# A change to a kernel

A Trainium2 kernel in raw Bass. Each change is traced through the code before it is run; then its result is given, and at the end why.

## The inputs

From the reference program:

~~~python
D_MODEL = 1024
BATCH = 1
SEQ = 512
DEPTH = 1
DEC_BATCH = 8
DEC_SEQ = 1
PAST_LEN = 256
PAGE_SIZE = 128
HEAD_DIM = 64
H_FOX = 8
H_NSA = 8
H_KV = 2
GQA_GROUP = H_NSA // H_KV
W_FOX = H_FOX * HEAD_DIM
W_NSA = H_NSA * HEAD_DIM
W_KV = H_KV * HEAD_DIM
D_FF = 2816
CMP_STRIDE = 16
CMP_LEN = 32
CMP_RATIO = CMP_LEN // CMP_STRIDE
CMP_HIDDEN = HEAD_DIM
SLC_LEN = 64
SLC_TOPN = 16
WINDOW = 512
ROPE_THETA = 10000.0
Q_BLOCK = 128
EPS = 1e-6
NEG = -1e30
FORCE_SCORE = 1e4
N_PAGES = PAST_LEN // PAGE_SIZE
N_POOL = (5 * DEC_BATCH * N_PAGES + 3) // 4
WIN_BUF = min(WINDOW, PAST_LEN)
IN_SPLITS = (W_FOX, W_FOX, W_FOX, H_FOX, W_NSA, 6 * W_KV, 3 * H_NSA)
IN_COLS = W_FOX * 3 + H_FOX + W_NSA + 6 * W_KV + 3 * H_NSA
kernel_name = 'hymba_fox_nsa_macaron_decode_step'
~~~

The reference program's inputs, by name, type and shape:

~~~text
x_prompt: float32 [1, 512, 1024]
x_sample: float32 [8, 1, 1024]
cache_fox_kv: float32 [1, 20, 128, 2, 8, 64]
cache_fox_logf: float32 [1, 20, 128, 8]
cache_nsa_kv: float32 [1, 20, 128, 4, 2, 64]
state_nsa_win_kv: float32 [1, 8, 256, 2, 2, 64]
page_table: int32 [8, 2]
g_ffn1_pre: float32 [1, 1024]
w_ffn1_gate: float32 [1, 1024, 2816]
w_ffn1_up: float32 [1, 1024, 2816]
w_ffn1_down: float32 [1, 2816, 1024]
g_ffn1_post: float32 [1, 1024]
g_mix_pre: float32 [1, 1024]
w_in: float32 [1, 1024, 2848]
b_fox_f: float32 [1, 8]
w_cmpk_1: float32 [1, 2048, 64]
w_cmpk_2: float32 [1, 64, 64]
pe_cmpk: float32 [1, 32, 64]
w_cmpv_1: float32 [1, 2048, 64]
w_cmpv_2: float32 [1, 64, 64]
pe_cmpv: float32 [1, 32, 64]
g_fox_out: float32 [1, 512]
g_nsa_out: float32 [1, 512]
w_out: float32 [1, 1024, 1024]
g_mix_post: float32 [1, 1024]
g_ffn2_pre: float32 [1, 1024]
w_ffn2_gate: float32 [1, 1024, 2816]
w_ffn2_up: float32 [1, 1024, 2816]
w_ffn2_down: float32 [1, 2816, 1024]
g_ffn2_post: float32 [1, 1024]
~~~

## The kernel

This version passes the check below. Parts that the changes do not touch are left out, as marked.

~~~python
from contextlib import ExitStack
import numpy as np
import concourse.bass as bass
from concourse import mybir
F32 = mybir.dt.float32
F32R = mybir.dt.float32r
BF16 = mybir.dt.bfloat16
I32 = mybir.dt.int32
ALU = mybir.AluOpType
ACT = mybir.ActivationFunctionType
AX = mybir.AxisListType
P = 128
D_MODEL, SEQ, DEC, PAST, PAGE = 1024, 512, 8, 256, 128
TOK = SEQ + DEC
HALF = TOK // 2
DH, HF, HN, HKV = 64, 8, 8, 2
D_FF = 2816
CMP_STRIDE, CMP_LEN = 16, 32
THETA, EPS, NEG = 10000.0, 1e-6, -1e30
KT = D_MODEL // P
FT = D_FF // P
QT = SEQ // P
SCALE = DH ** -0.5
GROUPS = (12, 10)
NPG = PAST // PAGE
NPAGE = DEC * NPG
N_POOL = (5 * NPAGE + 3) // 4
NEWK = PAST + 1
N_CMP = (SEQ - CMP_LEN) // CMP_STRIDE + 1
N_CMP_S = (PAST - CMP_LEN) // CMP_STRIDE + 1
XLEN = SEQ + DEC * PAST + CMP_LEN
N_WIN = (XLEN - CMP_LEN) // CMP_STRIDE + 1
KCMP = NEWK + N_CMP_S
ROWS = DEC * HF
KF_SLOTS = 5
HID_FROM, HID_PER_UNIT = 52, 2
TILES = (["fg"] + ["fq"] * 4 + ["fk"] * 4 + ["fv"] * 4
         + ["nq"] * 4 + ["cmpk", "slck", "wink", "cmpv", "slcv", "winv"])
NB1 = 13
NPROJ = len(TILES)
ROPED = ("nq", "cmpk", "slck", "wink")
AUXED = ROPED + ("fg", "fv", "slcv", "winv")
STACKED = ("fq", "nq", "fk", "slck", "wink")
STORED = {5 + n: ("fox", n) for n in range(8)}
STORED.update({17: ("nsa", 0), 20: ("nsa", 1), 18: ("nsa", 2), 21: ("nsa", 3), 19: ("win", 0), 22: ("win", 1)})
CONSTS = [("ident", P), ("ones", P), ("rot", P), ("cos", TOK), ("sin", TOK), ("cmask", P), ("cok", P),
          ("pick", 4 * ROWS), ("is_h", HF), ("is_b", DEC), ("is_kv", HKV), ("eps", 2),
          ("causal", P), ("sel", HF * P)]
GAINS = ["ffn1_pre", "ffn1_post", "mix_pre", "out", "mix_post", "ffn2_pre", "ffn2_post"]
FFN_ITEMS = 2 * FT + 2 * 2 * KT
IT_PROJ = FFN_ITEMS
IT_OUT = IT_PROJ + NPROJ
IT_F2 = IT_OUT + KT
N_ITEMS = IT_F2 + FFN_ITEMS
FFN_STEPS = FFN_ITEMS // 2
def const_columns():
    at, out = 0, {}
    for name, n in CONSTS:
        out[name] = (at, at + n)
        at += n
    return out, at
def ffn_phases():
    out, n, gates = [], 0, 0
    for g, size in enumerate(GROUPS):
        out.append(("gu", g, size, n, gates))
        out.append(("down", g, KT, n + size, gates + size))
        n += size + KT
        gates += size
    return out
def transfers():
    out, k = [], 0
    for f in (1, 2):
        part = []
        for kind, g, size, _, gates in ffn_phases():
            part += [(f"gu{f}", gates + m, 2) if kind == "gu" else (f"down{f}{g}", m, 2) for m in range(size)]
        if f == 1:
            part += [("in", 2 * m, min(2, NPROJ - 2 * m)) for m in range((NPROJ + 1) // 2)]
            part += [("out", 2 * m, 2) for m in range(KT // 2)]
        for name, idx, n in part:
            out.append((name, idx, k, n))
            k += n
    return out
def of_kind(j, kinds):
    return sum(t in kinds for t in TILES[:j])
def unit(v):
    if v < 4 * HF:
        return True, v // 4, 0, v % 4, v // 4
    w = v - 4 * HF
    return False, w // 8, (w // 4) % 2, w % 4, HF + w // 4
def runs_of_pair(t):
    return range(2 * t, 2 * t + 2) if t < 4 else range(HF + 4 * (t - 4), HF + 4 * (t - 3))
class Step:
    def __init__(self, phase, par, m=None, i=None):
        self.kind, self.g, self.size, before, gates = phase
        self.number, self.i, self.par = m, i, par
        self.m = m if i is None else i * 2 + (2 + par)
        self.M = self.m + before
        self.gate = self.m + gates
        self.offset = before + 2 + par
def run_ffn(eng, body):
    for phase in ffn_phases():
        size = phase[2]
        for m in (0, 1):
            body(Step(phase, m, m=m))
        with eng.Fori(0, (size - 4) // 2) as i:
            for par in (0, 1):
                body(Step(phase, par, i=i))
        for m in (size - 2, size - 1):
            body(Step(phase, m % 2, m=m))
def layer_kernel(nc, I, O):
    with ExitStack() as ctx:
        made = {}
        def sem(name):
            if name not in made:
                made[name] = ctx.enter_context(nc.semaphore(name))
            return made[name]
# ... lines 117 to 122 left out
        def since(name, stage, n):
            each, stages = signals[name]
            return n + each * stages.index(stage)
        base = 16640
        room = nc.sbuf_usable_end // 32 * 32 - base - 512
        ctx.enter_context(nc.sbuf_tensor("reserved", [P, room // 4], F32))
        class Region:
            def __init__(self, start, size):
                self.at, self.end = start, start + size
            def put(self, name, shape, dt):
                here = self.at
                size = int(np.prod(shape[1:])) * (2 if dt == BF16 else 4)
                self.at += -(-size // 32) * 32
                assert self.at <= self.end, (name, self.at, self.end)
                return nc.alloc_sbuf_tensor_at(name, shape, dt, offset=here)
# ... lines 138 to 141 left out
        C = fixed.put("consts", [P, kept], F32)
# ... lines 143 to 146 left out
        selb = fixed.put("selb", [P, HF * P], BF16)
        cumb = fixed.put("cumb", [P, SEQ], BF16)
        row_max = fixed.put("row_max", [P, 96], F32)
        row_sum = fixed.put("row_sum", [P, 96], F32)
# ... lines 151 to 159 left out
        H = dense.put("H", [P, KT, TOK], F32)
        xh0 = dense.at
        XH = dense.put("XH", [P, KT, TOK], F32R)
        xl0 = dense.at
        XL = dense.put("XL", [P, KT, TOK], F32R)
        w_at = dense.at
        RAW = dense.put("RAW", [P, 2, 2, KT * P], F32)
        WH = dense.put("WH", [P, 2, KT * P], F32R)
        WL = dense.put("WL", [P, 2, KT * P], F32R)
        a0, asize = dense.end, base + room - dense.end
        ffn = Region(a0, asize)
        UH = ffn.put("UH", [P, GROUPS[0], TOK], F32R)
        UL = ffn.put("UL", [P, GROUPS[0], TOK], F32R)
        Y = ffn.put("Y", [P, KT, TOK], F32)
        GT = ffn.put("GT", [P, 2, TOK], F32)
        UT = ffn.put("UT", [P, 2, TOK], F32)
        ST = ffn.put("ST", [P, 2, TOK], F32)
        HT = ffn.put("HT", [P, 2, TOK], F32)
        SQ = ffn.put("SQ", [P, 2, TOK], F32)
        ACC = ffn.put("ACC", [P, TOK], F32)
        att = Region(a0, asize)
        OT = att.put("OT", [P, 8, TOK], F32)
        q0 = att.at
        QST = att.put("QST", [P, 8, 2, SEQ], F32R)
        k0 = att.at
        KST = att.put("KST", [P, 8, SEQ], F32R)
        v0 = att.at
        VT = att.put("VT", [P, QT, 512], F32)
        p0 = att.at
        PTS = att.put("PTS", [P, 2, QT, SEQ], F32)
        t0 = att.at
        TR = att.put("TR", [P, 4, TOK], F32)
        r0 = att.at
        PR = att.put("PR", [P, 4, SEQ], F32)
        att.at = r0 + 4 * tile_b
        v_new = att.put("v_new", [DEC, 768], F32)
        HID = [att.put("HIDK", [P, N_WIN], F32), att.put("HIDV", [P, N_WIN], F32)]
        W2 = att.put("W2", [P, 2, P], F32)
        rope = Region(r0, 4 * tile_b)
        RO = rope.put("RO", [P, 2, TOK], F32)
        RC = rope.put("RC", [P, TOK], F32)
        RS = rope.put("RS", [P, TOK], F32)
        fgr = Region(p0, 16384)
        LF = [fgr.put(f"LF{i}", [P, TOK], F32) for i in range(5)]
# ... lines 204 to 208 left out
        X = [stage.put("XK", [P, XLEN], F32), stage.put("XV", [P, XLEN], F32)]
        QBF = stage.put("QBF", [P, 4, DEC * ROWS], F32)
        QBN = stage.put("QBN", [P, DEC * ROWS], F32)
        KF = Region(w_at, 2 * XLEN * 4).put("KF", [P, KF_SLOTS, 4, NEWK], F32)
        cs = Region(k0, 16384)
        SCT = cs.put("SCT", [P, 2, SEQ], F32)
        SCM = cs.put("SCM", [P, QT, HN, 32], F32)
        PC = cs.put("PC", [P, QT, HN, 32], F32)
        PCT = cs.put("PCT", [P, 2, SEQ], F32)
# ... lines 218 to 220 left out
        KCS = cv.put("KCS", [P, 2, P], F32R)
        VCZ = cv.put("VCZ", [P, 4, P], F32)
# ... lines 223 to 225 left out
        VF = [nc.alloc_sbuf_tensor_at("VF0", [P, 8, 512], F32, offset=xh0),
              nc.alloc_sbuf_tensor_at("VF1", [P, 8, 512], F32, offset=xl0)]
        dq = Region(q0, 32768)
        PZ = [None, None, dq.put("PZW", [P, NPG, DEC * ROWS], F32)]
        SC = [None, None, dq.put("SW", [ROWS, NEWK], F32)]
        dk = Region(k0, 16384)
        KW = dk.put("KW", [P, DEC, NEWK], F32)
        PZ[1] = dk.put("PZS", [P, NPG, DEC * ROWS], F32)
        OS = dk.put("OS", [ROWS, 2, DH], F32)
        dp = Region(p0, 16384)
        KD = dp.put("KD", [P, DEC, KCMP], F32)
        PZ[0] = dp.put("PZF", [P, NPG, DEC * ROWS], F32)
        LFS = dp.put("LFS", [ROWS, NEWK], F32)
        CUMS = dp.put("CUMS", [ROWS, NEWK], F32)
        EN = dp.put("EN", [ROWS, HKV, DH], F32)
        VW = nc.alloc_sbuf_tensor_at("VW", [P, NPAGE, P], F32, offset=t0)
        VS = nc.alloc_sbuf_tensor_at("VS", [P, NPAGE, P], F32, offset=r0)
# ... lines 243 to 245 left out
        EF = dv.put("EF", [ROWS, HF, DH], F32)
        PN = dv.put("PN", [ROWS, 3, DEC], F32)
        PNT = dv.put("PNT", [DEC, 3, ROWS], F32)
        PCX = dv.put("PCX", [ROWS, DEC, 16], F32)
        PCZ = dv.put("PCZ", [P, ROWS], F32)
        GB = dv.put("GB", [ROWS, 4, DEC], F32)
# ... lines 252 to 256 left out
        OR = on.put("OR", [P, 2, TOK], F32)
        OACC = on.put("OACC", [P, 2, TOK], F32)
        osq = Region(r0, 4 * tile_b)
        OSQ = osq.put("OSQ", [P, 3, TOK], F32)
        ps = ctx.enter_context(nc.psum_tensor("ps", [P, 8, 512], F32))
        def const(name):
            a, b = cc[name]
            return C[:, a:b]
        ident, ones = const("ident"), const("ones")
        cos, sin = const("cos"), const("sin")
        def gain(name, t):
            n = KT * GAINS.index(name) + t
            return gains[:, n:n + 1]
        def halves(slot):
            return ps[:, 2 * slot:2 * slot + 2, 0:HALF]
        def two(ap):
            return ap.rearrange("p (a n) -> p a n", a=2)
        def row(t, n):
            if isinstance(n, int):
                return t[:, n, :]
            return t[:, bass.ds(n, 1), :].rearrange("p a n -> p (a n)")
        def view(ap, start, dims):
            return bass.AP(ap.tensor, ap.offset + start, [list(ap.ap[0])] + dims)
        dmas = transfers()
        where = {}
        for d, (_, _, k, n) in enumerate(dmas):
            for j in range(n):
                where[k + j] = (d, j)
        D_F = (0, len(dmas) - FFN_STEPS)
        IT_F = (0, IT_F2)
        def item_width(k):
            if IT_PROJ <= k < IT_F2:
                return KT * P
            M = (k if k < IT_PROJ else k - IT_F2) // 2
            for kind, g, size, before, _ in ffn_phases():
                if before <= M < before + size:
                    return (KT if kind == "gu" else GROUPS[g] // 2) * P
# ... lines 294 to 296 left out
        def raw_behind(f, s, e):
            d = D_F[f] + 1 + s.offset
            return d % 2, s.i * 16 + 16 * (d // 2 + 1), e
        def splitter(eng, part):
            def write(k, par, slot, count, j, width):
                if not isinstance(k, int) or k >= 2:
                    eng.wait_ge(used, k - 1)
                if part == "hi":
                    eng.wait_ge(w_raw[slot], count)
                    nc.scalar.copy(WH[:, par, 0:width], RAW[:, slot, j, 0:width]).then_inc(w_hi, 1)
                else:
                    eng.wait_ge(w_hi, k + 1)
                    nc.vector.tensor_tensor(WL[:, par, 0:width], RAW[:, slot, j, 0:width],
                                            WH[:, par, 0:width], ALU.subtract).then_inc(w_lo, 1)
            def item(k):
                if k < N_ITEMS:
                    d, j = where[k]
                    write(k, k % 2, d % 2, 16 * (d // 2 + 1), j, item_width(k))
            def behind(f, s, e):
                if s.number is not None:
                    item(IT_F[f] + 2 * s.M + 2 + e)
                    return
                slot, count, j = raw_behind(f, s, e)
                width = (KT if s.kind == "gu" else GROUPS[s.g] // 2) * P
                write(s.M * 2 + (IT_F[f] + 2 + e), (IT_F[f] + e) % 2, slot, count, j, width)
            return item, behind
        def stored_sem(j):
            name, n = STORED[j]
            if name == "nsa" and n < 2:
                return f"nsa{n}_stored"
            return f"r_stored{of_kind(j, ROPED) % 2}" if TILES[j] in ROPED else f"t_stored{j % 4}"
        def stored_count(j):
            return 16 * (1 + sum(stored_sem(i) == stored_sem(j) for i in STORED if i < j))
        POST = {"a": "ffn1_post", "b": "mix_post", "c": "ffn2_post"}
        def score_bank(v):
            return v % 4 if unit(v)[0] else (v - 4 * HF) % 3
        def turn_out(eng, copy, w, name):
            _, _, _, i, run = unit(w)
            eng.wait_ge(sem("att_turned"), w + 1)
            if run >= 2:
                eng.wait_ge(sem("att_pv"), run - 1)
            copy(PTS[:, run % 2, 0:i + 1, P * i:P * i + P],
                 ps[:, 4 + w % 2, 0:P * (i + 1)].rearrange("p (a n) -> p a n", n=P)).then_inc(sem(name), 1)
        block = ctx.enter_context(nc.Block())
        @block.sync
        def _(sp):
            def source(name, idx, n):
                if name in ("in", "out"):
                    return I["w_" + name][idx:idx + n].rearrange("i p n -> p i n")
                return I["w_" + name][bass.ds(idx, 1)].rearrange("a p i n -> p (a i) n")
            def stream(first, count):
                for d in range(first, first + count):
                    name, idx, k, n = dmas[d]
                    if d >= 2:
                        done = dmas[d - 2][2] + dmas[d - 2][3]
                        sp.wait_ge(w_hi, done)
                        sp.wait_ge(w_lo, done)
                    width = I["w_" + name].shape[-1]
                    sp.dma_start(RAW[:, d % 2, 0:n, 0:width], source(name, idx, n)).then_inc(w_raw[d % 2], 16)
# ... lines 356 to 380 left out
            sp.dma_start(O["win_old"], I["win_old"]).then_inc(sem("old_stored"), 16)
            stream_ffn(0, True)
            n_in = (NPROJ + 1) // 2
            mid = FFN_STEPS
# ... lines 385 to 403 left out
            def fox_keys(b):
                for h in range(NPG):
                    sp.dma_start(KF[:, b % KF_SLOTS, :, h * PAGE:(h + 1) * PAGE],
                                 I["fox_k"][bass.ds(page[b * NPG + h], 1)].rearrange("a p t n -> p (a t) n")
                                 ).then_inc(sem(f"kf_in{b % KF_SLOTS}"), 16)
# ... lines 409 to 445 left out
        def _(act):
            split, split_behind = splitter(act, "hi")
            def finished(s, t, par, number):
                if number is None or number >= 2:
                    act.wait_ge(sem("acc"), since("acc", s, t - 1))
                nc.scalar.activation(SQ[:, par, :], row(Y, t), ACT.Square).then_inc(sem("ysq"), 1)
                act.wait_ge(sem("ysq"), since("ysq", s, t + 1))
                g = KT * GAINS.index(POST[s])
                col = gains[:, bass.ds(t + g, 1)] if number is None else gains[:, t + g:t + g + 1]
                nc.scalar.activation(row(Y, t), row(Y, t), ACT.Copy, scale=col).then_inc(sem("yg"), 1)
            def rstd(s, kind, factor, dst, done):
                act.wait_ge(sem(kind), since(kind, s, 1))
                e = 1 if factor == 4 else 0
                nc.scalar.activation(two(ST[:, 0, :]), halves(2), ACT.Ln, scale=factor / D_MODEL,
                                     bias=const("eps")[:, e:e + 1]).then_inc(sem(kind + "_ln"), 1)
                act.wait_ge(sem(kind + "_ln"), since(kind + "_ln", s, 1))
                nc.scalar.activation(dst, ST[:, 0, :], ACT.Exp, scale=-0.5).then_inc(sem(done), 1)
            def operands(s, name, arrived):
                for t in range(KT):
                    arrived(t)
                    nc.scalar.activation(XH[:, t, :], H[:, t, :], ACT.Copy, scale=gain(name, t)).then_inc(
                        sem("xhi"), 1)
                    nc.scalar.activation(Y[:, t, :], H[:, t, :], ACT.Square).then_inc(sem("hsq"), 1)
                rstd(s, "hss", 1, R1[:, :], "rstd")
            def after(s, name):
                rstd(s, "yss", 4 if s in "ac" else 1, GT[:, 0, :], "yrstd")
                if name is None:
                    return
                operands(s, name, lambda t: act.wait_ge(sem("mixed"), since("mixed", s, t + 1)))
            def ffn(f, s):
                def body(st):
                    split_behind(f, st, 0)
                    if st.kind == "gu":
                        act.wait_ge(sem("evac"), since("evac", f, st.M * 2 + 1))
                        if st.number is None or st.gate >= 2:
                            act.wait_ge(sem("hid"), since("hid", f, st.gate - 1))
                        nc.scalar.activation(ST[:, st.par, :], GT[:, st.par, :], ACT.Silu).then_inc(
                            sem("silu"), 1)
                    split_behind(f, st, 1)
                    if st.kind == "gu":
                        act.wait_ge(sem("hid"), since("hid", f, st.gate + 1))
                        nc.scalar.copy(row(UH, st.m), HT[:, st.par, :]).then_inc(sem("hid_hi"), 1)
                    elif st.g == 1:
                        act.wait_ge(sem("evac"), since("evac", f, st.M * 2 + 2))
                        finished(s, st.m, st.par, st.number)
                run_ffn(act, body)
            act.wait_ge(sem("gains_in"), 16)
            split(0)
            def arrived(t):
                act.wait_ge(sem(f"x_in{t // 2}"), 16)
                if t == 3:
                    split(1)
                if t == 7:
                    act.wait_ge(sem("consts_in"), 16)
# ... lines 500 to 521 left out
            def store(j):
                if j in STORED:
                    name, n = STORED[j]
                    src = RO[:, of_kind(j, ROPED) % 2, :] if TILES[j] in ROPED else TR[:, j % 4, :]
                    act.dma_start(O[name][n], src).then_inc(sem(stored_sem(j)), 16)
            def late_part(j):
# ... lines 528 to 532 left out
                elif kind in AUXED:
                    act.wait_ge(sem("turned"), of_kind(j, AUXED) + 1)
                    turned = ps[:, 4, :].rearrange("p (a n) -> p a n", a=QT)
                    if kind == "fg":
                        nc.scalar.activation(gates[:, :, :], turned[:, :, 0:24], ACT.Sigmoid)
                        act.wait_ge(sem("new_cleared"), 1)
                        nc.scalar.activation(fg_new[0:24, :], TR[0:24, 0, SEQ:TOK], ACT.Sigmoid).then_inc(
                            sem("turned_out"), 1)
# ... lines 541 to 545 left out
            def softplus():
                act.wait_ge(sem("lf_abs"), 1)
                nc.scalar.activation(LF[2][32:40, :], LF[1][32:40, :], ACT.Exp, scale=-1.0).then_inc(
                    sem("lf_exp"), 1)
                act.wait_ge(sem("lf_exp"), 1)
                nc.scalar.activation(LF[3][32:40, :], LF[2][32:40, :], ACT.Ln,
                                     bias=ones[32:40, 0:1]).then_inc(sem("lf_ln"), 1)
            def forget_out():
                act.wait_ge(sem("lf_done"), 1)
                act.dma_start(O["logf"], LF[4][32:40, :]).then_inc(sem("lf_stored"), 16)
                act.wait_ge(sem("new_cleared"), 1)
                nc.scalar.copy(fg_new[32:40, :], LF[4][32:40, SEQ:TOK]).then_inc(sem("lf_new"), 1)
            def project(j0, j1):
# ... lines 559 to 573 left out
            def pair_out(t):
                act.wait_ge(sem("att_pv"), runs_of_pair(t)[-1] + 1)
                nc.scalar.copy(OT[:, t, 0:SEQ], ps[:, 6 + t % 2, :]).then_inc(sem("att_out"), 1)
            def attention(u0, u1, pairs):
                pairs = list(pairs)
                for v in range(u0, u1 + 3):
                    if v < u1:
                        W = P * (unit(v)[3] + 1)
# ... lines 582 to 648 left out
                act.wait_ge(sem("oss"), g + 1)
                nc.scalar.activation(two(OR[:, g, :]), halves(2 + g), ACT.Ln, scale=1.0 / 512,
                                     bias=const("eps")[:, 0:1]).then_inc(sem("oss_ln"), 1)
                act.wait_ge(sem("oss_ln"), g + 1)
# ... lines 653 to 668 left out
        def _(dve):
            split, split_behind = splitter(dve, "lo")
            chain = [0]
            def link(ins):
                chain[0] += 1
                ins.then_inc(sem("dve_chain"), 1)
                dve.wait_ge(sem("dve_chain"), chain[0])
            def low(s, name, t):
                dve.wait_ge(sem("xhi"), since("xhi", s, t + 1))
                src = OT if s == "o" else H
                nc.vector.scalar_tensor_tensor(out=XL[:, t, :], in0=src[:, t, :], scalar=gain(name, t),
                                               in1=XH[:, t, :], op0=ALU.mult, op1=ALU.subtract).then_inc(
                    sem("xlo"), 1)
            def token_rstd(s):
                dve.wait_ge(sem("hsq"), since("hsq", s, KT))
                for n in (4, 2):
                    link(nc.vector.tensor_tensor(Y[:, 0:n, :], Y[:, 0:n, :], Y[:, n:2 * n, :], ALU.add))
                nc.vector.tensor_tensor(Y[:, 0, :], Y[:, 0, :], Y[:, 1, :], ALU.add).then_inc(
                    sem("hacc"), 1)
                dve.wait_ge(sem("rstd"), since("rstd", s, 1))
# ... lines 689 to 701 left out
            def ffn(f, s):
                def body(st):
                    k = st.M * 2 + IT_F[f]
                    if st.kind == "gu":
                        dve.wait_ge(used, k + 1)
                        nc.vector.tensor_tensor(two(GT[:, st.par, :]), halves(0), two(R1[:, :]),
                                                ALU.mult).then_inc(sem("evac"), 1)
                        split_behind(f, st, 0)
                        dve.wait_ge(used, k + 2)
                        nc.vector.tensor_tensor(two(UT[:, st.par, :]), halves(1), two(R1[:, :]),
                                                ALU.mult).then_inc(sem("evac"), 1)
                        split_behind(f, st, 1)
                        dve.wait_ge(sem("silu"), since("silu", f, st.gate + 1))
                        dve.wait_ge(sem("evac"), since("evac", f, st.M * 2 + 2))
                        if st.number is None or st.gate >= 2:
                            dve.wait_ge(sem("hid_lo"), since("hid_lo", f, st.gate - 1))
                        nc.vector.tensor_tensor(HT[:, st.par, :], ST[:, st.par, :], UT[:, st.par, :],
                                                ALU.mult).then_inc(sem("hid"), 1)
                        return
                    split_behind(f, st, 0)
                    dve.wait_ge(used, k + 2)
                    if st.g == 0:
                        nc.vector.tensor_copy(two(row(Y, st.m)), halves(st.par)).then_inc(sem("evac"), 2)
                    else:
                        nc.vector.tensor_tensor(two(row(Y, st.m)), two(row(Y, st.m)), halves(st.par),
                                                ALU.add).then_inc(sem("evac"), 2)
                    split_behind(f, st, 1)
                run_ffn(dve, body)
# ... lines 730 to 771 left out
            def forget_arguments():
                r = slice(32, 32 + HF)
                bias = gains[r, KT * len(GAINS):KT * len(GAINS) + 1]
                link(nc.vector.tensor_scalar(LF[0][r, :], TR[r, 0, :], bias, None, ALU.add))
                nc.vector.scalar_tensor_tensor(out=LF[1][r, :], in0=LF[0][r, :], scalar=-1.0, in1=LF[0][r, :],
                                               op0=ALU.mult, op1=ALU.max).then_inc(sem("lf_abs"), 1)
            def forget_gates():
                r = slice(32, 32 + HF)
                dve.wait_ge(sem("lf_ln"), 1)
                nc.vector.scalar_tensor_tensor(out=LF[4][r, :], in0=LF[0][r, :], scalar=0.0, in1=LF[3][r, :],
                                               op0=ALU.min, op1=ALU.subtract).then_inc(sem("lf_done"), 1)
            def forget_sums(step):
# ... lines 784 to 788 left out
                elif step == 1:
                    link(nc.vector.tensor_copy(cum_hi[r, :], LF[1][r, 0:SEQ]))
                    dve.wait_ge(sem("new_cleared"), 1)
                    nc.vector.tensor_copy(cumb[0:HF, :], LF[1][r, 0:SEQ])
                elif step == 2:
                    link(nc.vector.tensor_tensor(LF[2][r, 0:SEQ], LF[1][r, 0:SEQ], cum_hi[r, :], ALU.subtract))
                    link(nc.vector.tensor_copy(cumb[r, :], LF[2][r, 0:SEQ]))
                else:
                    link(nc.vector.tensor_tensor(LF[3][r, 0:SEQ], LF[2][r, 0:SEQ], cumb[r, :], ALU.subtract))
                    nc.vector.tensor_copy(cumb[64:64 + HF, :], LF[3][r, 0:SEQ]).then_inc(sem("cum_ready"), 1)
            def cast_constants():
                dve.wait_ge(sem("late_in"), 16)
                nc.vector.tensor_copy(identb[:, :], ident)
                nc.vector.tensor_copy(causalb[:, :], late[:, 0:P])
                nc.vector.tensor_copy(selb[:, :], late[:, P:P + HF * P]).then_inc(sem("bf_ready"), 1)
# ... lines 804 to 835 left out
            def attention(u0, u1):
                for v in range(u0, u1 + 3):
                    if v < u1:
                        W = P * (unit(v)[3] + 1)
                        dve.wait_ge(sem("att_scored"), v + 1)
                        nc.vector.reduce_max(row_max[:, v:v + 1], ps[:, score_bank(v), 0:W], AX.X,
                                             negate=True).then_inc(sem("att_max"), 1)
                    u = v - 1
                    if u0 <= u < u1:
# ... lines 845 to 884 left out
            def by_tile(name):
                return view(const(name), 0, [[32, QT], [0, HN], [1, 32]])
            def by_row(t):
                return view(t[:, :, :], 0, [[HN, QT], [1, HN], [0, 32]])
# ... lines 889 to 924 left out
            link(nc.vector.tensor_tensor(SC[0][:, :], ps[0:ROWS, 0, 0:NEWK], CUMS[:, :], ALU.subtract))
            nc.vector.reduce_max(dmax[:, 0:1], SC[0][:, :], AX.X, negate=True).then_inc(sem("d_max"), 1)
            for n, bank, a, b in ((1, 2, 0, NEWK), (3, 2, NEWK, KCMP), (2, 3, 0, NEWK)):
                dve.wait_ge(sem("d_scored"), bank - 1)
                nc.vector.reduce_max(dmax[:, n:n + 1], ps[0:ROWS, bank, a:b], AX.X, negate=True).then_inc(
                    sem("d_max"), 1)
            for n, (buf, a, b) in enumerate(((0, 0, NEWK), (1, 0, NEWK), (2, 0, NEWK), (1, NEWK, KCMP))):
# ... lines 932 to 989 left out
        def _(pool):
            nc.gpsimd.memset(fg_new[:, :], 0.0)
            nc.gpsimd.memset(cumb[:, :], 0.0).then_inc(sem("new_cleared"), 1)
            def accumulate(s, t, par, number):
                if number == KT - 1:
                    return
                pool.wait_ge(sem("ysq"), since("ysq", s, t + 1))
                if number == 0:
                    nc.gpsimd.tensor_copy(ACC[:, :], SQ[:, 0, :]).then_inc(sem("acc"), 1)
                    return
                pool.wait_ge(sem("acc"), since("acc", s, t))
                nc.gpsimd.tensor_tensor(ACC[:, :], ACC[:, :], SQ[:, par, :], ALU.add).then_inc(
                    sem("acc"), 1)
            def ffn(f, s):
                def body(st):
                    if st.kind == "gu":
                        pool.wait_ge(sem("hid_hi"), since("hid_hi", f, st.gate + 1))
                        nc.gpsimd.tensor_tensor(row(UL, st.m), HT[:, st.par, :], row(UH, st.m),
                                                ALU.subtract).then_inc(sem("hid_lo"), 1)
                    elif st.g == 1:
                        accumulate(s, st.m, st.par, st.number)
                run_ffn(pool, body)
            def after(s):
                for t in range(KT):
                    pool.wait_ge(sem("normed"), since("normed", s, t + 1))
                    nc.gpsimd.tensor_tensor(H[:, t, :], H[:, t, :], UT[:, t % 2, :], ALU.add).then_inc(
                        sem("mixed"), 1)
            def project(j0, j1):
                for j in range(j0, j1):
                    if TILES[j] in ROPED:
                        r = of_kind(j, ROPED)
                        pool.wait_ge(sem("projected"), j + 1)
                        if r >= 1:
                            pool.wait_ge(sem("roped"), r)
                        nc.gpsimd.tensor_tensor(RC[:, :], TR[:, j % 4, :], cos, ALU.mult).then_inc(
                            sem("rope_cos"), 1)
            def attention(u0, u1):
                for u in range(u0, u1):
                    fox, h, br, i, _ = unit(u)
                    W = P * (i + 1)
                    pool.wait_ge(sem("att_inv"), u + 1)
                    if fox:
                        nc.gpsimd.tensor_scalar(PR[:, u % 4, 0:W], PR[:, u % 4, 0:W], row_inv[:, u:u + 1], None,
                                                ALU.mult).then_inc(sem("att_scaled"), 1)
                    else:
                        c = 3 * h + 1 + br
                        nc.gpsimd.tensor_scalar(PR[:, u % 4, 0:W], PR[:, u % 4, 0:W], row_inv[:, u:u + 1],
                                                gates[:, i, c:c + 1], ALU.mult, ALU.mult).then_inc(
                            sem("att_scaled"), 1)
            ffn(0, "a")
            after("a")
            attention(0, 4 * HF)
            project(NB1, NPROJ)
            pool.wait_ge(used, IT_OUT)
            nc.gpsimd.memset(QBF[:, :, :], 0.0)
            nc.gpsimd.memset(QBN[:, :], 0.0).then_inc(sem("qb_cleared"), 1)
            attention(4 * HF, 96)
            pool.wait_ge(sem("att_pv"), HF + 2 * HN)
            nc.gpsimd.memset(KCS[:, :, :].bitcast(F32), 0.0).then_inc(sem("kc_cleared"), 1)
            nc.gpsimd.memset(VCZ[:, :, :], 0.0).then_inc(sem("vc_cleared"), 1)
            nc.gpsimd.memset(PZ[0][:, :, :], 0.0).then_inc(sem("pz_cleared0"), 1)
            pool.wait_ge(sem("cmp_scored"), HN)
            nc.gpsimd.memset(PZ[2][:, :, :], 0.0).then_inc(sem("pz_cleared2"), 1)
            pool.wait_ge(sem("cmp_pv"), 4)
            nc.gpsimd.memset(PZ[1][:, :, :], 0.0).then_inc(sem("pz_cleared1"), 1)
            for t in range(KT):
                accumulate("b", t, t % 2, t)
            after("b")
            ffn(1, "c")
            after("c")
        @block.tensor
        def _(pe):
            def ready(k):
                pe.wait_ge(w_hi, k + 1)
                pe.wait_ge(w_lo, k + 1)
            def products(par, n, xh, xl, slot, first=True, last=True, kt0=0, arrived=None):
                for kt in range(n):
                    if arrived:
                        arrived(kt)
                    cols = slice(kt * P, kt * P + P)
                    for p, (w, x) in enumerate(((WH, xh), (WH, xl), (WL, xh))):
                        for half in (0, 1):
                            q = nc.tensor.matmul(ps[:, 2 * slot + half, 0:HALF], w[:, par, cols],
                                                 x[:, kt0 + kt, half * HALF:(half + 1) * HALF],
                                                 start=first and kt == 0 and p == 0,
                                                 stop=last and kt == n - 1 and p == 2)
                q.then_inc(used, 1)
            def all_partitions(src, slot, start=True, stop=True):
                for half in (0, 1):
                    q = nc.tensor.matmul(ps[:, 2 * slot + half, 0:HALF], ones,
                                         src[:, half * HALF:(half + 1) * HALF], start=start, stop=stop)
                return q
            def token_squares(s):
                if s == "0":
                    pe.wait_ge(sem("consts_in"), 16)
                pe.wait_ge(sem("hacc"), since("hacc", s, 1))
                all_partitions(Y[:, 0, :], 2).then_inc(sem("hss"), 1)
            def output_squares(s):
                pe.wait_ge(sem("acc"), since("acc", s, KT - 1))
                all_partitions(ACC[:, :], 2, stop=False)
                pe.wait_ge(sem("ysq"), since("ysq", s, KT))
                all_partitions(SQ[:, (KT - 1) % 2, :], 2, start=False).then_inc(sem("yss"), 1)
            def ffn(f, before, s):
                def body(st):
                    k = st.M * 2 + IT_F[f]
                    known = st.number
                    if st.kind == "gu":
                        first = known == 0 and st.g == 0
                        ready(k)
                        if not first:
                            pe.wait_ge(sem("evac"), since("evac", f, st.M * 2 - (2 if known == 0 else 1)))
                        arrived = (lambda kt: pe.wait_ge(sem("xlo"), since("xlo", before, kt + 1))) if first else None
                        products(IT_F[f] % 2, KT, XH, XL, 0, arrived=arrived)
                        ready(k + 1)
                        if not first:
                            pe.wait_ge(sem("evac"), since("evac", f, st.M * 2))
                        products((IT_F[f] + 1) % 2, KT, XH, XL, 1)
                        if first:
                            token_squares(before)
                        return
                    n = GROUPS[st.g] // 2
                    if known == 0:
                        pe.wait_ge(sem("evac"), since("evac", f, st.M * 2 - 1))
                    else:
                        pe.wait_ge(sem("evac"), since("evac", f, st.M * 2 - 2))
                    hidden = sum(GROUPS[:st.g])
                    for e in (0, 1):
                        arrived = None
                        if known == 0:
                            arrived = lambda kt, e=e: pe.wait_ge(sem("hid_lo"), since("hid_lo", f, hidden + e * n + kt + 1))
                        ready(k + e)
                        products((IT_F[f] + e) % 2, n, UH, UL, st.par, first=e == 0, last=e == 1, kt0=e * n,
                                 arrived=arrived)
                run_ffn(pe, body)
                output_squares(s)
            ffn(0, "0", "a")
            def turn(j):
                kind = TILES[j]
                if kind not in AUXED:
                    return
                src = TR[:, j % 4, :]
                pe.wait_ge(sem("projected"), j + 1)
                if kind in ROPED:
                    if of_kind(j, ROPED):
                        pe.wait_ge(sem("rope_sin"), of_kind(j, ROPED))
                    for half in (0, 1):
                        q = nc.tensor.matmul(ps[:, 6 + half, 0:HALF], const("rot"),
                                             src[:, half * HALF:(half + 1) * HALF], start=True, stop=True)
                    q.then_inc(sem("turned"), 1)
                    return
                n = of_kind(j, ("fg", "fv", "slcv", "winv"))
                if n:
                    pe.wait_ge(sem("turned_out"), n)
                if kind != "fg":
                    nc.tensor.transpose(ps[0:DEC, 5, 0:P], src[:, SEQ:TOK], ident)
                for i in range(QT):
                    q = nc.tensor.transpose(ps[:, 4, i * P:i * P + P], src[:, i * P:i * P + P], ident)
                q.then_inc(sem("turned"), 1)
            def project(j0, j1):
                for j in range(j0, j1):
                    ready(IT_PROJ + j)
                    if j >= 2:
                        pe.wait_ge(sem("projected"), j - 1)
                    arrived = (lambda kt: pe.wait_ge(sem("xlo"), since("xlo", "a", kt + 1))) if j == 0 else None
                    products((IT_PROJ + j) % 2, KT, XH, XL, j % 2, arrived=arrived)
                    if j == 1:
                        token_squares("a")
                    if j > j0:
                        turn(j - 1)
                turn(j1 - 1)
            def scores(v):
                fox, h, br, i, _ = unit(v)
                W = P * (i + 1)
                n = max(W, 2 * P)
                k = h if fox else 2 * br + h // 4
                banks = 4 if fox else 3
                if v >= banks:
                    pe.wait_ge(sem("att_exp"), v - banks + 1)
                bank = ps[:, score_bank(v), :]
                for part in (0, 1):
                    nc.tensor.matmul(bank[:, 0:n], QST[:, h, part, i * P:i * P + P], KST[:, k, 0:n],
                                     start=part == 0, stop=False, skip_group_check=True)
                if fox:
                    nc.tensor.matmul(bank[:, 0:W], selb[:, h * P:h * P + P], cumb[:, 0:W],
                                     start=False, stop=False, skip_group_check=True)
                nc.tensor.matmul(bank[:, W - P:W], identb[:, :], causalb[:, :], start=False, stop=True,
                                 skip_group_check=True).then_inc(sem("att_scored"), 1)
            def turn_p(w):
                i = unit(w)[3]
                pe.wait_ge(sem("att_scaled"), w + 1)
                if w >= 2:
                    pe.wait_ge(sem("att_odd_out" if w % 2 else "att_even_out"), w // 2)
                for kb in range(i + 1):
                    q = nc.tensor.transpose(ps[:, 4 + w % 2, kb * P:kb * P + P],
                                            PR[:, w % 4, kb * P:kb * P + P], ident)
                q.then_inc(sem("att_turned"), 1)
            def weigh(run, kb):
# ... lines 1187 to 1194 left out
                q = nc.tensor.matmul(ps[64 * j:64 * j + 64, 6 + t % 2, kb * P:SEQ], VT[:, kb, c:c + DH],
                                     PTS[:, run % 2, kb, kb * P:SEQ], start=kb == 0 and br == 0,
                                     stop=kb == QT - 1 and (fox or br == 1), skip_group_check=True)
                if kb == QT - 1:
                    q.then_inc(sem("att_pv"), 1)
            def windows(step):
                for k in range(step * HID_PER_UNIT, (step + 1) * HID_PER_UNIT):
                    n, j = k // CMP_LEN, k % CMP_LEN
                    if j == 0:
                        pe.wait_ge(sem(f"cmp_in{n}"), 16 * (3 + NPAGE))
                        if n:
                            pe.wait_ge(sem("hid_out"), 1)
                    q = nc.tensor.matmul(ps[:, 3, 0:N_WIN], W1[n][:, j, :],
                                         view(X[n][:, :], j, [[CMP_STRIDE, N_WIN]]),
                                         start=j == 0, stop=j == CMP_LEN - 1)
                    if j == CMP_LEN - 1:
                        q.then_inc(sem("cmp_hid"), 1)
# ... lines 1212 to 1240 left out
            nc.tensor.matmul(ps[:, 0, 0:N_WIN - 1], W2[:, 0, :], HID[0][:, 0:N_WIN - 1],
                             start=True, stop=True).then_inc(sem("cmp_kv"), 1)
            pe.wait_ge(sem("cmp_gelu"), 2)
            nc.tensor.matmul(ps[0:32, 1, 0:P], HID[1][:, 0:32], W2[:, 1, :],
                             start=True, stop=True).then_inc(sem("cmp_kv"), 1)
            nc.tensor.matmul(ps[:, 2, 0:P], HID[1][:, 32:160], W2[:, 1, :],
                             start=True, stop=True).then_inc(sem("cmp_kv"), 1)
            pe.wait_ge(sem("kc_lo"), 2)
            pe.wait_ge(sem("kc_new"), 1)
# ... lines 1250 to 1279 left out
            for t in range(4):
                pe.wait_ge(sem("cmp_pct"), t // 2 + 1)
                nc.tensor.matmul(ps[:, 1 + t, :], VCZ[:, t, :], PCT[:, t // 2, :], start=True, stop=True).then_inc(
                    sem("cmp_pv"), 1)
            pe.wait_ge(sem("o_cmp"), 4)
            pe.wait_ge(sem("lf_new"), 1)
            for c in range(4):
                q = nc.tensor.matmul(ps[0:ROWS, 1, c * DEC:(c + 1) * DEC],
                                     const("pick")[0:64, c * ROWS:(c + 1) * ROWS], fg_new[0:64, :],
                                     start=True, stop=True)
            q.then_inc(sem("d_picked"), 1)
            pe.wait_ge(sem("kd_in"), 16 * NPAGE)
            pe.wait_ge(sem("kd_new"), 1)
            for b in range(DEC):
                q = nc.tensor.matmul(ps[0:ROWS, 2, 0:KCMP], QBN[:, b * ROWS:(b + 1) * ROWS], KD[:, b, :],
                                     start=b == 0, stop=b == DEC - 1)
            q.then_inc(sem("d_scored"), 1)
            pe.wait_ge(sem("kw_in"), 16)
            pe.wait_ge(sem("kw_new"), 1)
            for b in range(DEC):
                q = nc.tensor.matmul(ps[0:ROWS, 3, 0:NEWK], QBN[:, b * ROWS:(b + 1) * ROWS], KW[:, b, :],
                                     start=b == 0, stop=b == DEC - 1)
            q.then_inc(sem("d_scored"), 1)
            for n in range(3):
                pe.wait_ge(sem("d_p"), n + 1)
                if n == 2:
                    pe.wait_ge(sem("d_pz"), 1)
                for g in range(NPG):
                    q = nc.tensor.transpose(ps[:, 4 + n % 2, g * ROWS:(g + 1) * ROWS],
                                            SC[n][:, g * PAGE:(g + 1) * PAGE], ident[0:ROWS, 0:ROWS])
                q.then_inc(sem("d_turned"), 1)
            pe.wait_ge(sem("d_pn"), 1)
            for n in range(3):
                nc.tensor.transpose(ps[0:DEC, 7, n * ROWS:(n + 1) * ROWS], PN[:, n, :], ident[0:ROWS, 0:ROWS])
            nc.tensor.transpose(ps[:, 6, 0:ROWS], PCX[:, :, :].rearrange("p b n -> p (b n)"),
                                ident[0:ROWS, 0:ROWS]).then_inc(sem("d_new_turned"), 1)
            pe.wait_ge(sem("d_pz"), 1)
            pe.wait_ge(sem("d_pnt"), 1)
            pe.wait_ge(sem("vf_in"), 16 * NPAGE)
            for g in range(NPAGE):
                nc.tensor.matmul(ps[0:ROWS, 1, :], PZ[0][:, g % NPG, (g // NPG) * ROWS:(g // NPG + 1) * ROWS],
                                 VF[g // 8][:, g % 8, :], start=g == 0, stop=False)
            nc.tensor.matmul(ps[0:ROWS, 1, :], PNT[:, 0, :], v_new[:, 0:512], start=False,
                             stop=True).then_inc(sem("d_pv"), 1)
            pe.wait_ge(sem("d_pz"), 3)
            pe.wait_ge(sem("vs_in"), 16 * NPAGE)
            pe.wait_ge(sem("vw_in"), 16)
            for n, V in ((1, VS), (2, VW)):
                for g in range(NPAGE):
                    nc.tensor.matmul(ps[0:ROWS, 0, 0:P],
                                     PZ[n][:, g % NPG, (g // NPG) * ROWS:(g // NPG + 1) * ROWS],
                                     V[:, g, :], start=n == 1 and g == 0, stop=False)
                nc.tensor.matmul(ps[0:ROWS, 0, 0:P], PNT[:, n, :], v_new[:, 384 + n * P:512 + n * P],
                                 start=False, stop=False)
            nc.tensor.matmul(ps[0:ROWS, 0, 0:P], PCZ[:, :], vc_new[:, :], start=False, stop=True).then_inc(
                sem("d_pv"), 1)
            pe.wait_ge(sem("d_o"), 1)
            for g in (0, 1):
                nc.tensor.transpose(ps[0:DH, 4 + g, 0:ROWS], OS[:, g, :],
                                    ident[0:ROWS, 0:ROWS]).then_inc(sem("d_ot"), 1)
            pe.wait_ge(sem("o_all"), 2)
            for g in (0, 1):
                pe.wait_ge(sem("oacc"), 3 * g + 3)
                all_partitions(OACC[:, g, :], 2 + g).then_inc(sem("oss"), 1)
            for t in range(KT):
                ready(IT_OUT + t)
                if t >= 2:
                    pe.wait_ge(sem("ydone_b"), t - 1)
                arrived = (lambda kt: pe.wait_ge(sem("xlo"), since("xlo", "o", kt + 1))) if t == 0 else None
                products((IT_OUT + t) % 2, KT, XH, XL, t % 2, arrived=arrived)
            output_squares("b")
            ffn(1, "b", "c")
def positions():
    inv = (np.float32(THETA) ** (-np.arange(DH // 2, dtype=np.float32) / np.float32(DH // 2))).astype(np.float32)
    pos = np.concatenate([np.arange(SEQ), np.full(DEC, PAST)]).astype(np.float32)
    ang = np.tile(inv, P // (DH // 2))[:, None] * pos[None, :]
    rot = np.zeros((P, P), np.float32)
    for m in range(P):
        low = m % DH < DH // 2
        rot[m + (DH // 2 if low else -(DH // 2)), m] = -1.0 if low else 1.0
    return np.cos(ang).astype(np.float32), np.sin(ang).astype(np.float32), rot
def constants():
    cc, n = const_columns()
    out = np.zeros((P, n), np.float32)
    cos, sin, rot = positions()
    p = np.arange(P)
    query = (np.arange(QT)[None, :, None] * P + p[:, None, None])
    end = np.arange(32)[None, None, :] * CMP_STRIDE + CMP_LEN - 1
    ok = ((end <= query) & (np.arange(32) < N_CMP)[None, None, :]).astype(np.float32).reshape(P, QT * 32)
    pick = np.zeros((P, 4, DEC, HF), np.float32)
    sel = np.zeros((P, HF, P), np.float32)
    for h in range(HF):
        for c in range(3):
            pick[3 * h + c, c, :, h] = 1.0
        pick[32 + h, 3, :, h] = 1.0
        for part in range(3):
            sel[32 * part + h, h, :] = -1.0
    values = {
        "ident": np.eye(P), "ones": np.ones((P, P)), "rot": rot, "cos": cos, "sin": sin,
        "cmask": np.where(ok > 0, 0.0, NEG), "cok": ok, "pick": pick.reshape(P, -1),
        "is_h": (p % HF)[:, None] == np.arange(HF), "is_b": (p // HF)[:, None] == np.arange(DEC),
        "is_kv": ((p % HF) // (HN // HKV))[:, None] == np.arange(HKV),
        "eps": np.tile([EPS, 4 * EPS], (P, 1)),
        "causal": np.where(p[None, :] <= p[:, None], 0.0, NEG), "sel": sel.reshape(P, -1)}
    for name, (a, b) in cc.items():
        out[:, a:b] = values[name]
    return out
def lay_out(x):
    def get(name):
        return np.asarray(x[name])
    def items(w):
        k, n = w.shape
        return w.reshape(k // P, P, n // P, P).transpose(2, 1, 0, 3)
    out = {"consts": constants()}
    tokens = np.concatenate([get("x_prompt")[0], get("x_sample")[:, 0]], axis=0)
    out["x"] = tokens.T.reshape(KT, P, TOK).transpose(1, 0, 2)
    cols = [get("g_" + n)[0].reshape(KT, P).T for n in ("ffn1_pre", "ffn1_post", "mix_pre")]
    cols.append(np.concatenate([get("g_fox_out")[0], get("g_nsa_out")[0]]).reshape(KT, P).T)
    cols += [get("g_" + n)[0].reshape(KT, P).T for n in ("mix_post", "ffn2_pre", "ffn2_post")]
    bias = np.zeros((P, 1), np.float32)
    bias[32:32 + HF, 0] = get("b_fox_f")[0]
    out["gains"] = np.concatenate(cols + [bias], axis=1)
    for f in (1, 2):
        gu = np.stack([items(get(f"w_ffn{f}_gate")[0]), items(get(f"w_ffn{f}_up")[0])], axis=2)
# ... lines 1404 to 1443 left out
OUTPUTS = {"y": (P, KT, TOK), "fox": (8, P, TOK), "logf": (HF, TOK), "nsa": (4, P, TOK), "win": (2, P, TOK),
           "win_old": (DEC * PAST, 2 * P)}
def kernel(**inputs):
# ... lines 1447 to 1450 left out
    I = {n: nc.dram_tensor(f"in_{n}", a.shape, mybir.dt.from_np(a.dtype), kind="ExternalInput").ap()
         for n, a in arrays.items()}
    O = {n: nc.dram_tensor(f"out_{n}", s, F32, kind="ExternalOutput").ap() for n, s in OUTPUTS.items()}
# ... lines 1454 to 1463 left out
    def prompt(a):
        return np.ascontiguousarray(a[None, None, :SEQ])
    def sample(a):
        return np.ascontiguousarray(a[None, SEQ:, None])
# ... lines 1468 to 1471 left out
~~~

## The check

Each version is built for the chip and then run in the instruction-level simulator with its race detector on. The run must end, and the outputs must be finite and agree with the reference within bounds. A version can fail by a data race, a semaphore race, a deadlock, NaN or inf, wrong values, a read of memory that it has not written, or a refusal by the build. The simulator fills memory that was never written with NaN and refuses most reads of bytes that still belong to an earlier tile. The race detector takes semaphore waits and drains, with what follows from them, as order. Queue order serves between TensorE's matmuls and transposes, except in the row-tile case below; on another engine it does not order a compute instruction's write after an earlier compute instruction's read, whatever the distance. It also counts as data races, when nothing orders them, two engines on one PSUM bank and 32-partition quadrant, reads included; two matmuls from different row tiles of one tiling mode into one bank and quadrant; and two Pool instructions in which different Q7 cores both read or both write the same 16 partitions, the cores being counted from each operand's start partition. A wait on an engine's compute instruction covers its earlier compute instructions. Most reads of SBUF or PSUM bytes last written under another tensor's name are refused, padding included.

## Change 1, to the kernel above

~~~diff
--- before.py
+++ after.py
@@ -32,6 +32,7 @@
 N_WIN = (XLEN - CMP_LEN) // CMP_STRIDE + 1
 KCMP = NEWK + N_CMP_S
 ROWS = DEC * HF
+WARM = (34, 28, 20)
 KF_SLOTS = 5
 HID_FROM, HID_PER_UNIT = 52, 2
 TILES = (["fg"] + ["fq"] * 4 + ["fk"] * 4 + ["fv"] * 4
@@ -1079,6 +1080,9 @@
                     q = nc.tensor.matmul(ps[:, 2 * slot + half, 0:HALF], ones,
                                          src[:, half * HALF:(half + 1) * HALF], start=start, stop=stop)
                 return q
+            def keep_warm(count, bank=7):
+                for _ in range(count):
+                    nc.tensor.matmul(ps[:, bank, :], cumb[:, 0:P], cumb[:, :], start=True, stop=True)
             def token_squares(s):
                 if s == "0":
                     pe.wait_ge(sem("consts_in"), 16)
@@ -1122,7 +1126,10 @@
                                  arrived=arrived)
                 run_ffn(pe, body)
                 output_squares(s)
+            pe.wait_ge(sem("new_cleared"), 1)
+            keep_warm(WARM[0])
             ffn(0, "0", "a")
+            keep_warm(WARM[1])
             def turn(j):
                 kind = TILES[j]
                 if kind not in AUXED:
@@ -1341,6 +1348,7 @@
             for g in (0, 1):
                 pe.wait_ge(sem("oacc"), 3 * g + 3)
                 all_partitions(OACC[:, g, :], 2 + g).then_inc(sem("oss"), 1)
+            keep_warm(WARM[2], bank=0)
             for t in range(KT):
                 ready(IT_OUT + t)
                 if t >= 2:
@@ -1348,6 +1356,7 @@
                 arrived = (lambda kt: pe.wait_ge(sem("xlo"), since("xlo", "o", kt + 1))) if t == 0 else None
                 products((IT_OUT + t) % 2, KT, XH, XL, t % 2, arrived=arrived)
             output_squares("b")
+            keep_warm(WARM[1])
             ffn(1, "b", "c")
 def positions():
     inv = (np.float32(THETA) ** (-np.arange(DH // 2, dtype=np.float32) / np.float32(DH // 2))).astype(np.float32)
~~~

### Trace

1. The diff, hunk by hunk.
 - `WARM = (34, 28, 20)` is a new module tuple.
 - `keep_warm(count, bank=7)` is a new PE helper. It reads `cumb[:, 0:P]` and `cumb[:, :]` and writes `ps[:, bank, :]`, with no semaphore.
 - Before `ffn(0, "0", "a")`: a wait for `new_cleared` >= 1, then 34 matmuls into bank 7. After it: 28 into bank 7.
 - After the two `oss` sums: 20 into bank 0.
 - After `output_squares("b")`: 28 into bank 7.

2. Are the operands legal? `cumb` is `[P, SEQ]` BF16. The stationary slice is 128x128 and the moving operand 128x512. The output is 512 fp32, exactly one 2 KiB bank. The Trainium skill's PSUM page allows one bank per matmul and has a `first_mm` matmul clear the written bits of that whole bank. Each matmul has start and stop true, so it is a complete group and adds to nothing. `scores` already feeds `cumb` to PE as a moving operand. The names are in scope.

3. Who writes `cumb` before the first read? Pool runs `memset(cumb[:, :], 0.0).then_inc(sem("new_cleared"), 1)` as its second instruction, behind no wait. PE waits for 1 and the increment happens once, so the 128x512 zeros are complete and no cycle can form. The other printed waits on `new_cleared` also ask for 1 and remain met.

4. Can the second burst's reads of `cumb` race with DVE's `nc.vector.tensor_copy(cumb[0:HF, :], LF[1][r, 0:SEQ])`? That write derives from `LF[0]`, computed from `TR[r, 0, :]`, the evacuated projection of item j=0. That projection's `q.then_inc(used, 1)` follows all 28 matmuls in PE order. Its evacuation must await that product, and a wait on an engine's compute instruction covers its earlier compute instructions. The evacuation lines of `project` and part of `forget_sums` are left out, but this data dependence shows in `forget_arguments`. The burst's reads precede the write.

5. Bank 7 in the first two bursts. At the start nothing has touched PSUM. In `ffn`, `products` uses slots 0 and 1, banks 0 to 3, and `output_squares` uses slot 2, banks 4 and 5. ACT's `rstd` reads `halves(2)`, banks 4 and 5, possibly while the second burst runs, which is a different bank. The next writer of bank 7 is PE itself: `turn` writes `ps[:, 6 + half, 0:HALF]` with start true, and its readers follow `turned`. Queue order serves between these full-array matmuls.

6. Third burst, bank 0: is a reader still active? The last use is `ps[0:ROWS, 0, 0:P]`, ending with the `PCZ` matmul and `d_pv` = 2. Its result goes into `OS`, and PE waits `d_o` >= 1 before transposing both `OS[:, 0, :]` and `OS[:, 1, :]`. Those outputs then pass `o_all` >= 2 and `oacc` >= 6. The consuming lines are left out, but both halves of `OS` must exist at `d_o`, so bank 0 has been read by then. DVE's earlier read for `SC[0]` precedes `d_p`, which PE also waited for. Meanwhile ACT reads `halves(2 + g)`, banks 4 to 7; bank 0 is not among them, whereas bank 7 would have collided for g=1.

7. Values left in bank 0: by now `cumb` holds finite forget sums in partitions 0-7, 32-39 and 64-71, zeros elsewhere. Could they leak into the output projection? `products` at t=0 has `start=first and kt == 0 and p == 0`, so columns 0 to 259 are overwritten, and `halves(0)` reads only `0:HALF`. Closed. The RAW on `cumb` is older: `scores` already consumed the finished sums behind `cum_ready`'s chain, whose wait on PE is in left-out lines; the values themselves fed attention outputs awaited since.

8. Fourth burst, bank 7. Its last reader is ACT's Ln on `halves(3)` for g=1. That result goes into `OR`, from which operand tiles 4 to 7 are made; `low("o", ...)` waits `xhi`, and PE at t=0 waits `xlo` through kt=7 before finishing. So PE is past that read before `output_squares("b")`. Concurrently ACT's `after("b")` reads banks 4 and 5, and the `ydone_b` readers use banks 0 to 3. The earlier `ps[0:DEC, 7, ...]` read closed at `d_pnt`.

9. Do PE semaphore counts move? No added matmul increments anything, so `used`, `hss` and `yss` keep their values. The bursts sit outside `Fori`, so no loop count changes either.

10. Weighing: no fault was found. The riskiest access is the third burst's early write of bank 0, closed by `pe.wait_ge(sem("d_o"), 1)` with the later `o_all` and `oacc` waits. Next is the WAR on `cumb`, closed by item j=0's `used` increment. The forecast is that the version passes.

Verdict before the run: it passes the check (chance of passing: 94 in 100).

### Result

The version passed the check.

## Why change 1 passed

A near version failed with a data race:

~~~text
PsumBankConflict: PSUM bank conflict (core 0): Activation READ(ps) and the earlier PE WRITE(ps) both use PSUM bank 7, partitions 0-31, and nothing orders them: the earlier instruction is PE instruction #5288 and engine Activation is only synchronized with PE instructions through #5269.
Prior Instruction I-10498 :  PE Matmult out=[dt.float32@ps_set+3584:[[4096, 128], [1, 512]]] in=[dt.bfloat16@cumb_55_set:[[512, 128], [1, 512]], dt.bfloat16@cumb_55_set:[[512, 128], [1, 128]]] start_tensor_calc=True stop_tensor_calc=True tile_size=(128, 128) tile_position=(0, 0) 
[cut]
~~~

From that version to this one:

~~~diff
--- before.py
+++ after.py
@@ -1081,7 +1081,7 @@
                                          src[:, half * HALF:(half + 1) * HALF], start=start, stop=stop)
                 return q
-            def keep_warm(count):
+            def keep_warm(count, bank=7):
                 for _ in range(count):
-                    nc.tensor.matmul(ps[:, 7, :], cumb[:, 0:P], cumb[:, :], start=True, stop=True)
+                    nc.tensor.matmul(ps[:, bank, :], cumb[:, 0:P], cumb[:, :], start=True, stop=True)
             def token_squares(s):
                 if s == "0":
@@ -1349,5 +1349,5 @@
                 pe.wait_ge(sem("oacc"), 3 * g + 3)
                 all_partitions(OACC[:, g, :], 2 + g).then_inc(sem("oss"), 1)
-            keep_warm(WARM[2])
+            keep_warm(WARM[2], bank=0)
             for t in range(KT):
                 ready(IT_OUT + t)
~~~

The place most likely to break was the burst after the `oss` sums. Just before it, `all_partitions(OACC[:, g, :], 2 + g)` fills slots 2 and 3, that is banks 4 to 7, and ACT then reads `halves(2 + g)` for the Ln. For g=1 that is banks 6 and 7, and PE waits for nothing between the sum and the burst.

The near version wrote `ps[:, 7, :]` there. Its message shows a PE matmul on `cumb` at offset 3584, which is 7 x 512, and an Activation read of bank 7 synchronized only through PE #5269 while the write is #5288. The write comes 19 instructions after #5269, which fits one burst of `WARM[2]` = 20 behind the `oss` matmul, so the pair is likely the Ln on `halves(3)` and a matmul near the burst's end. The rule, from the check and the PSUM page: two engines on one bank and quadrant need an order.

`keep_warm(WARM[2], bank=0)` moves the writes off those banks. Bank 0's last product is the `d_pv` group; PE's waits on `d_o`, `o_all` and `oacc` follow it. `products` at t=0 then starts afresh with `start` true, so no warm value remains in the columns that are read.

The trace in hindsight. The forecast was right. Step 6 decided it: it set `halves(2 + g)`, banks 4 to 7, against bank 0 and said bank 7 would have collided for g=1, which the near version's message bears out.

Step 5 has one false detail: `turn` is not the next writer of bank 7 after the second burst. It writes banks 6 and 7 only for `ROPED` tiles, which begin at j = 13 = `NB1`, and Pool runs `attention(0, 4 * HF)` before `project(NB1, NPROJ)`, so the fox products of `weigh` into `6 + t % 2` come first. Those are PE matmuls too, with `start` true at `kb == 0`, so the step's conclusion stands. 

Steps 4, 6, 7 and 8 lean on left-out lines: the projection's evacuation, the readers of bank 0 and `OS`, the PE wait behind `cum_ready`, and ACT's and DVE's output steps. The pass settles those doubts for the simulator's check; on a chip they are not run.

To carry over. When dummy matmuls are added to keep PE busy, list for each burst the banks that other engines may still be reading from the PE results just before it, and choose a bank whose last reader PE has already waited for.
